# A change to a kernel

A Trainium2 kernel in raw Bass. Each change is traced through the code before it is run; then its result is given, and at the end why.

## The inputs

From the reference program:

~~~python
D_MODEL = 1024
BATCH = 1
SEQ = 512
DEPTH = 2
N_MIXERS = 2
N_LAYERS_A = (DEPTH + 1) // 2
N_LAYERS_B = DEPTH // 2
FOX_HEADS = 16
FOX_HEAD_DIM = D_MODEL // FOX_HEADS
Q_BLOCK = 128
FOX_IN = 4 * D_MODEL + FOX_HEADS
RET_HEADS = 4
RET_QK_DIM = D_MODEL // RET_HEADS
RET_V_DIM = 2 * D_MODEL // RET_HEADS
RET_CHUNK = 128
RET_IN = 2 * RET_HEADS * RET_QK_DIM + 2 * RET_HEADS * RET_V_DIM
N_GROUPS = 4
EXPERTS_PER_GROUP = 8
N_EXPERTS = N_GROUPS * EXPERTS_PER_GROUP
TOP_K = 2
EXPERT_FF = D_MODEL // 2
MOE_BLOCK = 128
EPS = 1e-6
NEG_INF = -1e30
ROPE_BASE = 10000.0
F32 = jnp.float32
GRID_W = 64
CTX_LEN = 256
ROPE_THETA = 10000.0
NORM_EPS = 1e-6
HEAD_DIM = 64
A_HEADS = 8
A_KV_HEADS = 2
A_WINDOW = 128
A_BLOCK = 128
B_HEADS = 8
B_Q_LORA = 384
B_KV_LORA = 256
B_NOPE = 64
B_ROPE = 32
B_V = 64
B_BLOCK = 128
C_HEADS = 16
C_KH = 8
C_KW = 16
A_WIDTH = A_HEADS * HEAD_DIM
A_KV_WIDTH = A_KV_HEADS * HEAD_DIM
B_WIDTH = B_HEADS * B_V
AB_MIX = A_WIDTH + B_WIDTH
def setup_inputs(seed=0):
    out = dict(first_inputs(seed))
    for name, value in second_inputs(seed + 1).items():
        if name != "x":
            out[name + "_2"] = value
    return out
def setup_inputs(seed=0):
    import zlib
    import numpy as np
    out = dict(_drawn_inputs(seed))
    spreads = {}
    factors = {'ret_gn_gain': 5.112,
     'norm_mix': 3.351,
     'router_group_b': 4.847,
     'router_expert_b': 5.041,
     'norm_final': 2.852,
     'ctx_2': 2.843,
     'ada_b_2': 7.329,
     'norm_g_2': 8.0,
     'a_sink_2': 8.0,
     'b_q_norm_g_2': 8.0,
     'b_w_uq_2': 4.763,
     'b_kv_norm_g_2': 8.0,
     'c_rpb_2': 7.887}
    for name, (base, spread) in spreads.items():
        noise = np.random.default_rng([zlib.crc32(name.encode()), seed]).standard_normal(out[name].shape)
        drawn = base * np.exp(spread * noise) if base else spread * noise
        out[name] = __import__('jax').numpy.asarray(drawn.astype(out[name].dtype))
    for name, factor in factors.items():
        out[name] = (out[name] * factor).astype(out[name].dtype)
    return out
~~~

## The kernel

This version passes the check below. Parts that the changes do not touch are left out, as marked.

~~~python
from contextlib import ExitStack
import numpy as np
import concourse.bass as bass
from concourse import mybir
F32 = mybir.dt.float32
U32 = mybir.dt.uint32
ALU = mybir.AluOpType
ACT = mybir.ActivationFunctionType
AXX = mybir.AxisListType.X
P = 128
D = 1024
KC = D // P
SEQ, CTX = 512, 256
NT, NCT = SEQ // P, CTX // P
NTA = NT + NCT
BANK = 512
# ... lines 17 to 19 left out
RET_H, RET_DK, RET_DV = 4, 256, 512
N_GROUPS, PER_GROUP = 4, 8
NE = N_GROUPS * PER_GROUP
NR = N_GROUPS + NE
FF = 512
BR = 64
# ... lines 26 to 30 left out
B_QK = B_NOPE + B_ROPE
# ... lines 32 to 34 left out
LATE = 2
C_ID, C_CAUSAL, C_ANTI, C_ONES, C_BEFORE = 0, 128, 256, 384, 512
C_IOTA, C_BASE, C_WIN = 640, 672, 704
C_COSA, C_SINA, C_COSB, C_SINB = 768, 896, 1024, 1088
# ... lines 39 to 45 stand in the diff
    i, j = np.arange(P)[:, None], np.arange(P)[None, :]
# ... lines 47 to 66 left out
        for at, fn in ((at_cos, np.cos), (at_sin, np.sin)):
            c[:, at:at + NT * 2 * n] = fn(ang).astype(f).reshape(NT, P, 2 * n).transpose(1, 0, 2).reshape(P, -1)
    half = RET_DK // 2
# ... lines 70 to 75 left out
def vectors(inputs):
    def columns(x):
        x = np.asarray(x)
# ... lines 79 to 85 stand in the diff
    v[:, V_END + 48:] = np.asarray(inputs["a_sink_2"])[0]
# ... lines 87 to 90 left out
    at = GRID - 1 - n // 2
    wide[:, :, at:at + n] = rpb
    return np.stack([wide[:, :, GRID - 1 - q:2 * GRID - 1 - q] for q in range(GRID)], 1)
def build(nc, io):
    ctx = ExitStack()
    with ctx:
# ... lines 97 to 99 left out
        def sem(name):
            if name not in sems:
                sems[name] = ctx.enter_context(nc.semaphore(name))
            return sems[name]
        def dram(name, shape):
            return nc.dram_tensor(name, shape, F32, kind="Internal").ap()
        H = sb("H", [P, NT, D])
        HC = sb("HC", [P, NCT, D])
        XT = sb("XT", [P, KC, NTA * P])
        ring = sb("ring", [P, RING, SLOT])
        cst = sb("cst", [P, C_ALL])
        cols = sb("cols", [P, P])
        modc = sb("modc", [P, 2, 24, 2])
        amod = sb("amod", [P, 2, KC, 2])
# ... lines 114 to 119 left out
        s2 = rt[:, 10, 0:64].rearrange("p (a b) -> p a b", a=4)
# ... lines 121 to 134 left out
        ident = cst[:, C_ID:C_ID + P]
        ones = cst[:, C_ONES:C_ONES + P]
        def bank(i, n=BANK, p=P):
            return psum[0:p, i * BANK:i * BANK + n]
# ... lines 139 to 148 left out
            def __init__(self, name):
                self.sem, self.n = sem(name), 0
# ... lines 151 to 154 left out
            def then(self, eng, ins):
                self.on(ins)
                eng.wait_ge(self.sem, self.n)
        dve_step = Count("dve_step")
# ... lines 159 to 183 left out
        timeline = []
# ... lines 185 to 187 left out
            def __init__(self, tag):
                self.tag, self.earlier = tag, [x for x in stages if self.kind and x.kind == self.kind]
                self.slack = {}
                stages.append(self)
                timeline.append(self)
# ... lines 193 to 195 left out
            def s(self, name):
                return sem(f"{self.kind or self.tag}_{name}")
            def at(self, name):
                return sum(x.totals().get(name, 0) for x in self.earlier)
            def till(self, name, k):
                return self.s(name), self.at(name) + k
# ... lines 202 to 259 left out
            dve.tensor_tensor(y, y, y0, ALU.mult).then_inc(stage.s("rstd"), 1)
# ... lines 261 to 269 left out
            def totals(self):
                return dict(squares=1, inv=1, root=1, rstd=1, rows_a=len(range(0, self.tiles, self.side)),
                            rows_v=self.tiles - len(range(0, self.tiles, self.side)),
                            turned=self.chunks, out_a=len(range(0, self.chunks, self.side)))
# ... lines 274 to 313 left out
        QUARTERS = (0, 0), (0, 1), (1, 0), (1, 1)
        class RawNorm(Stage):
            kind = "norm"
            shift = None
            def __init__(self, tag, gain, shift=None, diag=0):
                super().__init__(tag)
                self.gain, self.shift = gain, shift
# ... lines 321 to 334 stand in the diff
                for g in range(2):
# ... lines 336 to 342 left out
                for g in range(2):
                    pe.wait_ge(self.s("rstd"), self.at("rstd") + g + 1)
                    pe.wait_ge(self.s("rows_a"), self.at("rows_a") + 3 + g)
                    pe.matmul(bank(2 + g, 2 * P), ones, self.DIAG[:, g, :], start=True, stop=True).then_inc(self.s("spread"), 1)
            def take_turned(self, act):
# ... lines 348 to 367 stand in the diff
                    dve.tensor_tensor(self.DIAG[:, g, :].rearrange("p (t n) -> p t n", t=2), ident.unsqueeze(1).broadcast_to([P, 2, P]),
                                      r[:, 2 * g:2 * g + 2].unsqueeze(2).broadcast_to([P, 2, P]), ALU.mult).then_inc(self.s("rstd"), 1)
            def scale_columns(self, dve):
                for n, (g, h) in enumerate(QUARTERS):
# ... lines 372 to 384 stand in the diff
                    i = act.activation(self.junks[0], H[:, t, :], ACT.Square, accum_out=st[:, 0, t:t + 1])
                    if t < even[-1]:
                        act_step.then(act, i)
                i.then_inc(self.s("squares"), 1)
# ... lines 389 to 416 left out
        class Products(Stage):
            kind = "products"
            def totals(self):
# ... lines 420 to 429 stand in the diff
                self.jobs, self.count, self.banks, self.holder, self.width = [], {"v": 0, "a": 0, "p": 0}, 0, {}, width
                self.fills = 0
# ... lines 432 to 454 left out
            def taken(self, eng, j):
                eng.wait_ge(self.s("taken_" + j["eng"]), self.at("taken_" + j["eng"]) + j["k"])
# ... lines 457 to 466 left out
            def all_taken(self, eng):
                for who in "va":
                    eng.wait_ge(self.s("taken_" + who), self.at("taken_" + who) + self.count[who])
            def drains(self, eng, who, first=0, last=None):
                for j in self.jobs[first:last]:
                    if j["eng"] == who:
# ... lines 473 to 483 left out
                        j["take"](eng, [bank(b) for b in j["banks"]]).then_inc(self.s("taken_" + who), 1)
            def pool_sums(self, pool):
                if self.count["p"]:
# ... lines 487 to 492 stand in the diff
            def pool(self, pool):
                self.drains(pool, "p")
        def mm_T(u, at, k, n, cols_, x, tok, ntok, weights=Weights):
# ... lines 496 to 502 left out
        def mm_R(u, at, k, n, c0, width, x, t, weights=Weights):
# ... lines 504 to 517 left out
        def copy_out(side, dst, scale=None):
# ... lines 519 to 529 left out
            def take(eng, ps):
                return eng.activation(dst, ps[0][:, 0:dst.free_size()], func)
# ... lines 532 to 545 left out
        class Sevens:
            P1, U2, U3 = (XT[:, a:a + 2, SEQ:SEQ + 2 * P] for a in (2, 4, 6))
            def __init__(self, S, T1, T2, halves=None, split=()):
                self.S, self.T1, self.T2, self.split = S, T1, T2, split
                self.halves = halves or (XT[:, 0:4], XT[:, 4:8])
# ... lines 551 to 555 left out
            def token_sum(self, n):
                X, (S1, S2, S3, S4) = self.quarter, self.S
# ... lines 558 to 564 stand in the diff
                return Weights.view(u, 0, KC, 512)[:, 4 * h:4 * h + 4, 256 * m:256 * (m + 1)]
# ... lines 566 to 580 left out
            def fill(self, A, B, tokens_first, onto=False):
                def fill(pe, ps):
                    for i in range(2):
                        for c in range(4):
                            x, w = (A[:, c, i * P:(i + 1) * P], B[:, c, :]) if tokens_first else (B[:, c, i * P:(i + 1) * P], A[:, c, :])
                            m = pe.matmul(ps[0][:, 2 * P * i:2 * P * (i + 1)], x, w, start=(not onto and i == 0 and c == 0), stop=(c == 3),
# ... lines 587 to 593 stand in the diff
                was = lambda *names: [last[n] for n in names if n in last]
                def added(dst, src, plus):
                    return lambda dve: dve.tensor_tensor(dst, src, plus, ALU.add) if scale is None else \
                        dve.scalar_tensor_tensor(dst, src, scale, plus, ALU.mult, ALU.add)
# ... lines 598 to 605 stand in the diff
                def taker(s, m, plus):
# ... lines 607 to 614 stand in the diff
                    return take
# ... lines 616 to 619 left out
                        def take(act, ps):
                            for dst, part in out(s, m):
                                i = act.activation(dst, dst, func)
                            return i
# ... lines 624 to 663 left out
        def turned_whole(dst):
            return lambda s, m: [(dst[:, 2 * m:2 * m + 2, 256 * s:256 * (s + 1)], lambda x: x)]
        class OutProj(Stage):
            kind = "outproj"
            def totals(self):
                return dict(diag=len(self.gates()), spread=len(self.gates()), gate=len(self.gates()), filled=2 * self.tiles,
                            added=2 * self.tiles, summed=0 if self.layer is None else 2 * self.tiles)
# ... lines 671 to 684 left out
            def row(self, t):
                return H[:, t, :] if t < NT else HC[:, t - NT, :]
# ... lines 687 to 735 left out
                    pool.tensor_tensor(dst, self.tmp[:, n % 2, :], dst, ALU.add).then_inc(self.s("summed"), 1)
# ... lines 737 to 768 left out
            def totals(self):
                return dict(scored=self.units, max=self.units, exp=self.units, norm=self.units,
                            turned=self.first[-1], pt=self.first[-1], weighed=self.units // 2,
                            out=len(self.pairs), bias0=16 * self.heads * self.table,
                            bias1=16 * self.heads * self.table, banded=self.heads * self.table)
# ... lines 774 to 882 left out
                dve.tensor_scalar(p, p, sm[:, 2, n:n + 1], None, ALU.mult).then_inc(self.s("norm"), 1)
# ... lines 884 to 898 left out
                dve.tensor_scalar(p, p, sm[:, 2, n:n + 1], None, ALU.mult).then_inc(self.s("norm"), 1)
# ... lines 900 to 905 left out
            def diagonals(dve, ps):
                for c in range(KC):
                    i = dve.tensor_scalar(DIAG[:, c, :], ident, modc[:, layer, 16 + c, 0:1], None, ALU.mult)
                return i
# ... lines 910 to 987 left out
            def __init__(self, tag, layer, u, k, x, **more):
                super().__init__(tag, u, k, x, NT, **more)
                self.l = layer
                self.rows = region(2048, NT, D)
                self.after_last = (self.s("filled"), self.at("filled") + 2 * NT)
# ... lines 993 to 1340 left out
            def __init__(self, tag, on=(1, 6, 7)):
                super().__init__(tag, width=len(on), on=on)
# ... lines 1343 to 1347 left out
            def __init__(self, tag, counts):
                super().__init__(tag)
                self.counts = counts
            def totals(self):
                return self.counts
        class LaneHeads(Stage):
            kind = "attend"
            def totals(self):
                return dict(scored=16, max=16, exp=16, norm=16, turned=16, pt=16, weighed=16, out=8)
# ... lines 1357 to 1396 left out
                dve.tensor_scalar(rows[:, 1, :], HC[:, 1, :], s2[:, 3, 1:2], None, ALU.mult).then_inc(self.norm.s("rows_v"), 1)
# ... lines 1398 to 1416 left out
        class ContextMixing(ContextLane):
# ... lines 1418 to 1432 left out
                def unit(c0, n=256):
                    return CW.add((0, KC, n, w[:, c0:c0 + n]))
# ... lines 1435 to 1529 left out
                    dve.tensor_scalar(self.CQ[t], self.CQ[t], s2[:, 3, 4 + t:5 + t], None, ALU.mult).then_inc(self.lora.s("rows_v"), 1)
# ... lines 1531 to 1534 left out
                        dve.tensor_scalar(dst, src, gain, None, ALU.mult).then_inc(self.lora.s("out_v"), 1)
# ... lines 1536 to 1618 left out
                    dve.tensor_tensor(x, x, inv.unsqueeze(2).broadcast_to([P, NCT, CTX]), ALU.mult).then_inc(self.heads.s("norm"), 1)
# ... lines 1620 to 1694 left out
            def dve(self, dve, e, part):
                if part:
# ... lines 1697 to 1708 left out
                    if e == 27:
                        dve.wait_ge(self.s("kept"), 16 * 4)
# ... lines 1711 to 1716 stand in the diff
                act.dma_start(context_z, self.ZT).then_inc(self.s("kept"), 16)
            def stored(self, act):
                act.wait_ge(self.s("kept"), 16 * 7)
        class ContextValues(ContextLane):
            W0 = ContextLane.W0
            ZT, GATE, DIAG = region(W0, KC, CTX), region(W0 + 2048, D), region(W0 + 3072, KC, P)
            TMP, ROWS, JUNK = region(W0 + 4096, 2, 256), region(W0 + 4608, NCT, D), region(W0 + 6656, D)
# ... lines 1724 to 1738 left out
                        def take(dve, ps, q=q, t=t):
                            at, tmp = slice(256 * q, 256 * (q + 1)), self.TMP[:, t, :]
                            dve_step.then(dve, dve.tensor_tensor(tmp, ps[0][:, 0:256], self.GATE[:, at], ALU.mult))
                            return dve.tensor_tensor(HC[:, t, at], tmp, HC[:, t, at], ALU.add)
# ... lines 1743 to 1784 left out
                    act.dma_start(HC[:, 0, :], io["norm_final"].partition_broadcast(P)).then_inc(sem("second_gain"), 16)
# ... lines 1786 to 1789 left out
            def dve(self, dve, e, part):
                if not part:
                    return
                if e == self.FIRST:
                    for c in range(KC):
                        i = dve.tensor_scalar(self.DIAG[:, c, :], ident, modc[:, 0, 16 + c, 1:2], None, ALU.mult)
                    i.then_inc(self.s("diag"), 1)
# ... lines 1797 to 1800 left out
                    self.norm_dve(dve, self.ROWS)
# ... lines 1802 to 1807 stand in the diff
            def stored(self, act):
                act.wait_ge(self.s("kept"), 32)
        class Experts(Stage):
# ... lines 1811 to 1813 left out
# ... lines 1814 to 1819 stand in the diff
                self.l, self.after, self.route = layer, after, route
                self.slack = {(e, other): 1 for e in ("pe", "dve", "act") for other in done}
# ... lines 1822 to 1837 left out
# ... lines 1838 to 1843 stand in the diff
                return sem(f"{self.tag if name[:2] == 'x_' else self.kind}_{name}")
            def totals(self):
                slots = {f"ready{s}": 16 * sum(1 for v in range(3 * NE) if self.slot(v) == s) for s in range(self.SLOTS)}
                return dict(slots, gated=NE, upped=NE, downed=NE, turned=NE // 2, ht=NE, y=NE, xt=NE // 2, h=NE,
                            h_turned=NE, silu=NE, rows0=16 * (NE // 4 - 1), rows1=16 * NE // 4, stored0=16 * (NE - LATE) // 2, stored1=16 * (NE - LATE) // 2,
# ... lines 1849 to 1906 left out
            def stored(self, e):
                name = f"stored{e % 2}"
                return self.s(name), self.at(name) + 16 * (e // 2 + 1)
# ... lines 1910 to 1938 left out
            def pe(self, pe):
# ... lines 1940 to 1951 left out
                for e in range(NE):
                    if e == 0:
                        pe.wait_ge(*self.route.n("half_taken", 1))
# ... lines 1955 to 1959 left out
                    if e == 0:
# ... lines 1961 to 1978 stand in the diff
                        with pe.If(n > j):
                            pe.wait_ge(self.s("x_rows"), 16 * (j + 1))
                            pe.wait_ge(*self.summed(NT))
# ... lines 1982 to 1998 left out
            def weigh_late(self, pe):
                for t in range(NT):
# ... lines 2001 to 2010 stand in the diff
                                              self.route.LATE_GATE[:, t, e:e + 1], ALU.is_equal, ALU.mult)
                i.then_inc(self.s("late_placed"), 1)
            def lay_late(self, dve):
# ... lines 2014 to 2020 stand in the diff
# ... lines 2021 to 2027 left out
            def summed(self, n):
                return self.s("summed"), self.at("summed") + n
# ... lines 2030 to 2033 left out
            def take_ht(self, dve):
                return dve.tensor_copy(self.HT, bank(4, 4 * BR).rearrange("p (c t) -> p c t", c=4))
# ... lines 2036 to 2042 left out
            def dve(self, dve):
                for e in range(NE):
                    dve.wait_ge(self.s("silu"), self.at("silu") + e + 1)
                    self.hidden(dve).then_inc(self.s("h"), 1)
                    if e % 2 and e < NE - 1:
                        m = e // 2 + 1
# ... lines 2049 to 2056 stand in the diff
                    if e == NE - LATE - 2:
# ... lines 2058 to 2073 left out
            def act(self, act):
                def result(e):
                    act.wait_ge(self.s("downed"), self.at("downed") + e + 1)
                    if e >= 2:
                        act.wait_ge(*self.stored(e - 2))
                    act.activation(self.Y[e % 2], bank(5), ACT.Copy).then_inc(self.s("y"), 1)
# ... lines 2080 to 2091 stand in the diff
                    act.wait_ge(*self.stored(NE - LATE - 2 + half))
                    act.activation(self.Y[half], bank(self.LATE_BANKS[half]), ACT.Copy).then_inc(self.s("y"), 1)
# ... lines 2094 to 2139 left out
        class CombineNorm(RawNorm):
            JUNK = region(3 * NT * D, D)
            def __init__(self, tag, experts):
                super().__init__(tag, gain_cols(V_MIX + KC), diag=2 * NT * D)
                self.experts, self.lane = experts, experts.lane
                self.slack = {(e, other): 1 for e in ("pe", "dve", "act") for other in ("pe", "dve", "act")}
            def totals(self):
                return dict(super().totals(), squares=NT)
# ... lines 2148 to 2157 left out
            def dve(self, dve):
                ms, t_, y, r = (st[:, j, 0:NT] for j in range(4))
                dve.wait_ge(self.s("squares"), self.at("squares") + NT)
                dve_step.then(dve, dve.tensor_scalar(ms, ms, 1.0 / D, EPS, ALU.mult, ALU.add))
                root_of(dve, ms, y, t_, r)
# ... lines 2163 to 2213 stand in the diff
                self.half, self.z, self.c, self.nc_, self.tmp, self.QT, self.KT = half, z, c, nc_, tmp, QT, KT
                self.us, self.lead = (), 0
            def ds(self, name):
                return sem(f"decay_{name}")
            def sp(self, sp):
                for u in self.us:
                    Weights.load(sp, u)
                if not self.half:
# ... lines 2222 to 2230 stand in the diff
                    g = 8 * self.half + h
                    pool.dma_start(self.QT[64:65, h, :], self.c[g:g + 1, :]).then_inc(self.ds("laid"), 16)
                    pool.dma_start(self.KT[65:66, h, :], self.nc_[g:g + 1, :]).then_inc(self.ds("laid"), 16)
                if self.half:
                    route_weights(pool, 0)
                pool.wait_ge(self.ds("laid"), 16 * 16 * (self.half + 1))
# ... lines 2237 to 2270 left out
        class FetchingProducts(Products):
            pairs = ()
            norms = None
            def pool(self, pool):
                if self.norms:
# ... lines 2276 to 2285 stand in the diff
        def gain_cols(at):
            return lambda c: cols[:, at + c:at + c + 1]
# ... lines 2288 to 2308 left out
        def fox():
            QT, KT = region(12288, 8, SEQ), region(16384, 8, SEQ)
            V, GT = region(20480, NT, 512), region(22528, 4, SEQ)
            c, nc_, z, tmp = (region(24576 + 512 * i, SEQ) for i in range(4))
            bf = rt[:, 11, 16:17]
            norm = FirstNorm("n0", gain_cols(V_MIX))
            norm.slack = {(e, other): 1 for e in ("pe", "act", "dve", "pool") for other in done}
            w = io["fox_w_in"][0]
# ... lines 2317 to 2322 stand in the diff
            sevens = Sevens(quads[0:4], quads[4], quads[5])
            for g in range(2):
                p = FoxProducts(f"fox{g}", g, z, c, nc_, tmp, QT, KT)
                us, ms = [], []
# ... lines 2327 to 2383 left out
            def totals(self):
                return dict(scored=NT, decayed=NT, weighed=NT, squares=1, inv=1, root=1, rstd=1, normed=NT, gated=NT, turned=4, laid=2)
            def __init__(self, tag, h, inner, lead, first):
                super().__init__(tag)
                self.h, self.inner, self.lead, self.first = h, inner, lead, first
# ... lines 2389 to 2420 left out
                dve.tensor_copy(st[:, 0, 0:NT], R_MV[:, :, 1]).then_inc(self.s("squares"), 1)
# ... lines 2422 to 2449 left out
        def retention():
# ... lines 2451 to 2472 left out
            for h in range(RET_H):
# ... lines 2474 to 2482 left out
                use_units(p, *(u for u in (*qk, m0, uv, m1, ug, m2) if u is not None))
# ... lines 2484 to 2490 stand in the diff
                    sevens.begin(p).weight_sums(uv)
# ... lines 2492 to 2527 left out
                o = RouteProj("ro3", 1, u, 4, R_YT, **where) if last else OutProj(f"ro{h}", u, 4, R_YT, NT, **where)
# ... lines 2529 to 2535 stand in the diff
            if ctx_too:
                p.job(eng, mm_T(us, at, k, n, cs, x, SEQ, CTX), take_of(dst[:, SEQ:SEQ + CTX]), units=(us,),
                      release=(1,) if release else ())
        ZT_A, ZT_B = region(9216, 4, SEQ), region(24000, 4, SEQ)
        def mixer_a():
            QT, KT = region(12288, 8, SEQ), region(18432, 2, SEQ)
            V, ZT = region(19968, NTA, P), ZT_A
            QR, KR, TMP = region(0, NT, 512), region(2048, NT, P), region(2560, 4, 256)
            QSUM = region(17408, 2, 256)
# ... lines 2545 to 2550 left out
            uz = Weights.add((0, KC, 512, w[:, 768:1280]))
# ... lines 2552 to 2558 stand in the diff
                    pend.pop(0)()
            def turn_pairs(dve, s, m, sums, plus):
# ... lines 2561 to 2571 left out
                dve.tensor_tensor(dst[:, :, :, :, 0], tmp[0], tmp[1], ALU.subtract)
# ... lines 2573 to 2578 stand in the diff
                def later(t=t):
                    def take(eng, ps):
# ... lines 2581 to 2589 left out
            for t in range(NT):
# ... lines 2591 to 2599 left out
                def later(t=t, kr=kr, made=made):
                    def take(act, ps):
                        for g in range(2):
                            i = act.activation(KT[0:DH, g, t * P:(t + 1) * P], ps[0][g * DH:(g + 1) * DH, 0:P], ACT.Copy)
                        return i
# ... lines 2605 to 2613 stand in the diff
            def scores(h, i):
# ... lines 2615 to 2624 left out
            def __init__(self, tag, p, sides):
                super().__init__(tag)
                self.p, self.sides = p, sides
                self.items = [(k, t) for k in range(2) for t in range(NT)]
# ... lines 2629 to 2760 left out
                            def take(eng, ps):
                                src = ps[0][0:B_QK, :].rearrange("p (h t) -> p h t", h=4)
                                return eng.activation(dst[0:B_QK, :, t * P:(t + 1) * P], src, ACT.Copy, scale=sc or 1.0)
# ... lines 2764 to 2901 left out
~~~

## The check

Each version is built for the chip and then run in the instruction-level simulator with its race detector on. The run must end, and the outputs must be finite and agree with the reference within bounds. A version can fail by a data race, a semaphore race, a deadlock, NaN or inf, wrong values, a read of memory that it has not written, or a refusal by the build. The simulator fills memory that was never written with NaN and refuses most reads of bytes that still belong to an earlier tile.

## Change 1, to the kernel above

~~~diff
--- before.py
+++ after.py
@@ -39,7 +39,7 @@
 C_SLOT, C_TOKEN, C_VALUE, C_NONE = 1152, 1216, 1224, 1232
 C_ALL = 1240
 V_MIX, V_FFN, V_NG, V_C, V_CC, V_GN, V_BQ, V_BKV, V_FP = 0, 16, 32, 48, 56, 64, 80, 83, 88
-V_END = 104
+V_NF, V_END, V_GA = 104, 112, 112
 def constants():
     f = np.float32
     c = np.zeros((P, C_ALL), f)
@@ -79,7 +79,7 @@
         return x.reshape(-1, P).T
     v = np.zeros((P, V_END + 56), np.float32)
     for at, name in ((V_MIX, "norm_mix"), (V_FFN, "norm_ffn"), (V_NG, "norm_g_2"), (V_C, "c_2"), (V_CC, "c_ctx_2"),
-                     (V_GN, "ret_gn_gain"), (V_BQ, "b_q_norm_g_2"), (V_BKV, "b_kv_norm_g_2"), (V_END, "ada_b_2")):
+                     (V_GN, "ret_gn_gain"), (V_BQ, "b_q_norm_g_2"), (V_BKV, "b_kv_norm_g_2"), (V_NF, "norm_final"), (V_END, "ada_b_2")):
         x = columns(inputs[name])
         v[:, at:at + x.shape[1]] = x
     v[:, V_FP:V_FP + 2 * KC] = np.asarray(inputs["norm_ffn"]).reshape(2, P, KC).transpose(1, 0, 2).reshape(P, -1)
@@ -321,14 +321,14 @@
                 self.DIAG = region(diag, 2, 2 * P)
                 self.junks = region(diag + 1024, D), region(diag + 2048, D)
             def totals(self):
-                return dict(squares=1, turned=8, rows_a=8, rstd=2, spread=2, out_v=4, out_a=4 if self.shift else 0)
+                return dict(squares=1, turned=8, rows_a=8, rstd=2, spread=2, out_v=5 if self.shift else 4, out_a=3 if self.shift else 0)
             def row(self, t):
                 return H[:, t, :]
             def rows_there(self, pe, g):
                 pass
             def quarters(self):
-                name = "out_a" if self.shift else "out_v"
-                return [(self.s(name), self.at(name) + n + 1) for n in range(4)]
+                names = [("out_a", n + 1) for n in range(3)] + [("out_v", 5)] if self.shift else [("out_v", n + 1) for n in range(4)]
+                return [(self.s(name), self.at(name) + n) for name, n in names]
             def x(self, h, g):
                 return XT[:, 4 * h:4 * h + 4, 2 * P * g:2 * P * (g + 1)]
             def pe(self, pe):
@@ -348,20 +348,16 @@
                 for n in range(8):
                     g, j = divmod(n, 4)
                     act.wait_ge(self.s("turned"), self.at("turned") + n + 1)
-                    if self.shift:
-                        i = act.activation(XT[:, 2 * j:2 * j + 2, 2 * P * g:2 * P * (g + 1)],
-                                           bank(n).rearrange("p (c n) -> p c n", c=2), ACT.Copy)
-                    else:
-                        for c in (2 * j, 2 * j + 1):
-                            i = act.activation(XT[:, c, 2 * P * g:2 * P * (g + 1)], bank(n)[:, c % 2 * 2 * P:(c % 2 + 1) * 2 * P],
-                                               ACT.Copy, scale=self.gain(c))
+                    for c in (2 * j, 2 * j + 1):
+                        i = act.activation(XT[:, c, 2 * P * g:2 * P * (g + 1)], bank(n)[:, c % 2 * 2 * P:(c % 2 + 1) * 2 * P],
+                                           ACT.Copy, scale=self.gain(c))
                     i.then_inc(self.s("rows_a"), 1)
             def add_shift(self, act):
-                for n, (g, h) in enumerate(QUARTERS):
+                for n, (g, h) in enumerate(QUARTERS[:3]):
                     act.wait_ge(self.s("out_v"), self.at("out_v") + n + 1)
                     for c in range(4 * h, 4 * h + 4):
                         x = XT[:, c, 2 * P * g:2 * P * (g + 1)]
-                        i = act.activation(x, x, ACT.Identity, bias=self.shift(c))
+                        i = act.activation(x, x, ACT.Identity, bias=self.shift(c, c + 1))
                     i.then_inc(self.s("out_a"), 1)
             def diagonals(self, dve, r):
                 for g in range(2):
@@ -372,13 +368,12 @@
                     dve.wait_ge(self.s("spread"), self.at("spread") + g + 1)
                     dve.wait_ge(self.s("rows_a"), self.at("rows_a") + 4 * g + 2 * h + 2)
                     R = bank(2 + g, 2 * P)
-                    if self.shift:
-                        for c in range(4 * h, 4 * h + 4):
-                            x = XT[:, c, 2 * P * g:2 * P * (g + 1)]
-                            i = dve.scalar_tensor_tensor(x, x, self.gain(c), R, ALU.mult, ALU.mult)
-                    else:
-                        i = dve.tensor_tensor(self.x(h, g), self.x(h, g), R.unsqueeze(1).broadcast_to([P, 4, 2 * P]), ALU.mult)
-                    i.then_inc(self.s("out_v"), 1)
+                    dve.tensor_tensor(self.x(h, g), self.x(h, g), R.unsqueeze(1).broadcast_to([P, 4, 2 * P]), ALU.mult)\
+                        .then_inc(self.s("out_v"), 1)
+                if self.shift:
+                    dve.wait_ge(self.s("out_v"), self.at("out_v") + 4)
+                    dve.tensor_tensor(self.x(1, 1), self.x(1, 1), self.shift(4, 8).unsqueeze(2).broadcast_to([P, 4, 2 * P]), ALU.add)\
+                        .then_inc(self.s("out_v"), 1)
             def act(self, act):
                 even = range(0, NT, 2)
                 for t in even:
@@ -420,10 +415,11 @@
                 return dict(filled=self.fills, taken_v=self.count["v"], taken_a=self.count["a"], taken_p=self.count["p"], small=self.small)
             small = 0
             weights = Weights
-            gate = None
-            def behind(self, norm):
+            gate = lane = None
+            def behind(self, norm, lane=None):
+                self.lane = lane
                 self.gate = norm.quarters()
-                self.slack |= {(e, other): 1 for e in ("pe", "pool") for other in ("pe", "dve", "act")}
+                self.slack |= {(e, other): 1 for e in ("pe", "dve") for other in ("pe", "dve", "act")}
             def __init__(self, tag, width=8, on=None):
                 super().__init__(tag)
                 self.on = range(width) if on is None else on
@@ -487,6 +483,8 @@
                     self.drains(pool, "p")
                     pool.wait_ge(self.s("taken_p"), self.at("taken_p") + self.count["p"])
             def dve(self, dve):
+                if self.lane:
+                    self.lane.stored(dve)
                 self.drains(dve, "v")
             def act(self, act):
                 self.drains(act, "a")
@@ -558,7 +556,12 @@
                 dst, a, b, op = ((S1, X(0, 1), X(1, 1), ALU.add), (S2, S1, X(0, 0), ALU.subtract),
                                  (S3, X(0, 0), X(0, 1), ALU.subtract), (S4, X(1, 0), S2, ALU.subtract))[n - 1]
                 needs = {2: (1,), 4: (2,)}.get(n, ())
-                self.sums[n] = self.p.side("v", lambda dve, ps: dve.tensor_tensor(dst, a, b, op), needs=[self.sums[k] for k in needs])
+                gate = self.p.gate if n in (1, 3) else None
+                def take(dve, ps):
+                    if gate:
+                        dve.wait_ge(*gate[(3, 2)[n // 2]])
+                    return dve.tensor_tensor(dst, a, b, op)
+                self.sums[n] = self.p.side("v", take, needs=[self.sums[k] for k in needs])
             def wq(self, u, h, m):
                 if u in self.split:
                     return Weights.view(u, 2048 * m, KC, 256)[:, 4 * h:4 * h + 4, :]
@@ -587,7 +590,7 @@
                                           skip_group_check=True)
                     return m
                 return fill
-            def unit(self, u, tokens_first, out=None, scale=None, func=None, then=None, lead=False, hook=None, post=None, early=None, when=None):
+            def unit(self, u, tokens_first, out=None, scale=None, func=None, then=None, lead=False, hook=None, post=None, early=None):
                 p, X, S, w = self.p, self.quarter, self.S, lambda h, m: self.wq(u, h, m)
                 last = self.last
                 view = lambda ps: ps[0].rearrange("p (i n) -> p i n", i=2)
@@ -598,8 +601,6 @@
                 def copy_p1(act, ps):
                     return act.activation(self.P1, view(ps), ACT.Copy, scale=1.0 if scale is None else scale)
                 def take11(act, ps):
-                    if when:
-                        when(act)
                     for dst, part in out(0, 0):
                         i = act.activation(dst, part(view(ps)), func or ACT.Copy, scale=1.0 if scale is None else scale)
                     return i
@@ -607,8 +608,6 @@
                     if hook:
                         return lambda dve, ps: hook(dve, s, m, view(ps), plus)
                     def take(dve, ps):
-                        if when:
-                            when(dve)
                         for dst, part in out(s, m):
                             i = added(dst, part(view(ps)), part(plus))(dve)
                         return i
@@ -1711,6 +1710,8 @@
                         self.second[1].drains(dve, "v")
                 for step in self.steps(e, part):
                     self.attend_dve(dve, *step)
+            def taken_by(self, pe):
+                pe.wait_ge(*self.heads.till("out", self.HEADS // 2))
             def finished(self, act):
                 act.wait_ge(self.s("kept"), 16 * 6)
                 act.wait_ge(*self.heads.till("out", self.HEADS // 2))
@@ -1802,6 +1803,10 @@
                 if e == 14:
                     self.norm_out_dve(dve)
                 self.last.drains(dve, "v", *in_share(e, 15, 27, 16))
+                if e == 27:
+                    CombineNorms.gains(dve)
+            def taken_by(self, pe):
+                self.last.all_taken(pe)
             def finished(self, act):
                 self.last.all_taken(act)
                 act.dma_start(context_v_c, self.VC).then_inc(self.s("kept"), 16)
@@ -1814,6 +1819,7 @@
             YG = region(ARENA0 + SLOT, NT, 2, D)
             SUMS = (0, 2, 6, 4)
             LATE_BANKS = (5, 2)
+            BY_PE = 2
             def __init__(self, tag, layer, after, route, lane):
                 super().__init__(tag)
                 self.lane = lane
@@ -1838,6 +1844,7 @@
                 self.yb = y_dram.rearrange("(b p) (h n) -> b h p n", p=BR, h=2)
                 self.YX = x[:, 3072:3072 + BANK]
                 self.ST = self.XG[0][:, 0:NT * 3 * BR].rearrange("p (t r) -> p t r", t=NT)
+                self.OWN = self.XG[0][:, D - 2 * P:D - P], self.XG[0][:, D - P:D]
                 self.S = [self.XG[1][:, n * NT * P:(n + 1) * NT * P] for n in (1, 0)]
                 self.y_halves = y_dram.rearrange("r (h n) -> (r h) n", h=2)
             def s(self, name):
@@ -1961,18 +1968,19 @@
                         self.route.count(pe)
                     if e % 2 and e < NE - 1:
                         turn(e // 2 + 1)
-                    if e and not (self.l and e == NE - LATE):
+                    if e and e != NE - LATE:
                         down(e - 1)
                     self.lane.pe(pe, e, 0)
                     pe.wait_ge(self.s("h"), self.at("h") + e + 1)
                     self.turn_h(pe).then_inc(self.s("h_turned"), 1)
                     self.lane.pe(pe, e, 1)
-                    if self.l and e == NE - LATE - 1:
+                    if e == NE - LATE - 1:
                         down(e)
                     if e == NE - LATE:
                         self.turn_late(pe)
                 n = pe.value_load(ovn[0:1, 0:1], min_val=0, max_val=EXTRA)
                 down(NE - 1)
+                self.weigh_early(pe)
                 self.weigh_late(pe)
                 with pe.If(n > 0):
                     for j in range(EXTRA):
@@ -2001,10 +2009,21 @@
                     for half in range(2):
                         if t == 0:
                             pe.wait_ge(self.s("y"), self.at("y") + NE - LATE + half + 1)
-                        i = pe.matmul(bank(self.SUMS[t] + half), self.S[half][:, t * P:(t + 1) * P], self.Y[half], start=True, stop=True)
+                        i = pe.matmul(bank(self.SUMS[t] + half), self.S[half][:, t * P:(t + 1) * P], self.Y[half], start=(t != self.BY_PE),
+                                      stop=True, skip_group_check=True)
                     i.then_inc(self.s("late_weighed"), 1)
+            def weigh_early(self, pe):
+                t = self.BY_PE
+                self.lane.taken_by(pe)
+                pe.wait_ge(self.s(f"got{t}"), self.at(f"got{t}") + 16)
+                for half in range(2):
+                    for k in range(2):
+                        pe.matmul(bank(self.SUMS[t] + half), self.OWN[k], self.YG[:, t, k, half * BANK:(half + 1) * BANK],
+                                  start=(k == 0), stop=(k == 1))
             def place_late(self, dve):
                 dve.wait_ge(self.s("turned"), self.at("turned") + NE // 2 - 1)
+                for k in range(2):
+                    dve.tensor_scalar(self.OWN[k], ident, self.route.EARLY_GATES[:, k, self.BY_PE:self.BY_PE + 1], None, ALU.mult)
                 for t in range(NT):
                     for n, e in enumerate((0, 1, 0)):
                         i = dve.tensor_scalar(self.ST[:, t, n * BR:(n + 1) * BR], cst[:, C_SLOT:C_SLOT + BR], self.route.LATE_AT[:, t, e:e + 1],
@@ -2014,7 +2033,7 @@
                 dve.wait_ge(self.s("late_turned"), self.at("late_turned") + 1)
                 dve.tensor_copy(self.XG[1], psum[:, 2 * BANK:4 * BANK]).then_inc(self.s("late_laid"), 1)
             def collect_early(self, dve):
-                for t in range(NT):
+                for t in (x for x in range(NT) if x != self.BY_PE):
                     dve.wait_ge(self.s(f"got{t}"), self.at(f"got{t}") + 16)
                     for k in range(2):
                         i = dve.scalar_tensor_tensor(H[:, t, :], self.YG[:, t, k, :], self.route.EARLY_GATES[:, k, t:t + 1], H[:, t, :],
@@ -2049,8 +2068,9 @@
                         dve.wait_ge(self.s("turned"), self.at("turned") + m + 1)
                         self.take_x(dve, m, P).then_inc(self.s("xt"), 1)
                     self.lane.dve(dve, e, 0)
-                    dve.wait_ge(self.s("h_turned"), self.at("h_turned") + e + 1)
-                    self.take_ht(dve).then_inc(self.s("ht"), 1)
+                    if e < NE - 1:
+                        dve.wait_ge(self.s("h_turned"), self.at("h_turned") + e + 1)
+                        self.take_ht(dve).then_inc(self.s("ht"), 1)
                     if e == 0:
                         self.route.overflow(dve)
                     self.lane.dve(dve, e, 1)
@@ -2080,12 +2100,14 @@
                 for e in range(NE):
                     act.wait_ge(self.s("upped"), self.at("upped") + e + 1)
                     self.silu(act).then_inc(self.s("silu"), 1)
-                    if 0 < e < NE - LATE + (not self.l):
+                    if 0 < e < NE - LATE:
                         result(e - 1)
                     self.lane.act(act, e, 0)
                     self.lane.act(act, e, 1)
-                    if self.l and e == NE - LATE - 1:
+                    if e == NE - LATE - 1:
                         result(e)
+                act.wait_ge(self.s("h_turned"), self.at("h_turned") + NE)
+                act.activation(self.HT, bank(4, 4 * BR).rearrange("p (c t) -> p c t", c=4), ACT.Copy).then_inc(self.s("ht"), 1)
                 n = act.value_load(ovn[0:1, 0:1], min_val=0, max_val=EXTRA)
                 act.wait_ge(self.s("downed"), self.at("downed") + NE)
                 for half in range(2):
@@ -2163,51 +2185,50 @@
                 self.diagonals(dve, r)
                 self.scale_columns(dve)
         class CombineNorms(RawNorm):
-            Z = region(2 * NT * D, NT, D)
-            G, JUNK = HC[:, 0, :], region(13312, D)
+            JUNKS = region(2 * NT * D, NT, D)
+            G, GG = HC[:, 0, :], HC[:, 1, :]
             one, two = slice(0, NT), slice(NT, 2 * NT)
             def __init__(self, tag, experts):
-                super().__init__(tag, lambda c: amod[:, 0, c, 0:1], lambda c: modc[:, 0, c, 0:1], diag=NT * D)
+                super().__init__(tag, gain_cols(V_GA), lambda c, d: modc[:, 0, c:d, 0], diag=NT * D)
                 self.experts, self.lane = experts, experts.lane
                 self.slack = {(e, other): 1 for e in ("pe", "dve", "act") for other in ("pe", "dve", "act")}
             def totals(self):
-                return dict(super().totals(), squares=2 * NT, rows_v=NT)
-            def row(self, t):
-                return self.Z[:, t, :]
+                return dict(super().totals(), squares=NT)
             def rows_there(self, pe, g):
-                pe.wait_ge(self.s("rows_v"), self.at("rows_v") + 2 * g + 2)
+                pe.wait_ge(*self.experts.summed(2 * g + 2))
             def act(self, act):
-                for k in range(2):
-                    for t in range(NT):
-                        n = NT * k + t
-                        act.wait_ge(*((self.s("rows_v"), self.at("rows_v") + t + 1) if k else self.experts.summed(t + 1)))
-                        if n:
-                            act.wait_ge(self.s("squares"), self.at("squares") + n)
-                        act.activation(self.JUNK, (self.Z if k else H)[:, t, :], ACT.Square, accum_out=s2[:, 0, n:n + 1])\
-                            .then_inc(self.s("squares"), 1)
+                for t in range(NT):
+                    act.wait_ge(*self.experts.summed(t + 1))
+                    act.activation(self.JUNKS[:, t, :], H[:, t, :], ACT.Square, accum_out=s2[:, 0, t:t + 1]).then_inc(self.s("squares"), 1)
                 self.take_turned(act)
                 self.add_shift(act)
                 self.lane.stored(act)
+            @classmethod
+            def gains(cls, dve):
+                dve.wait_ge(sem("second_gain"), 16)
+                dve.tensor_tensor(cls.GG, cls.G, cls.G, ALU.mult)
+                dve_step.then(dve, dve.tensor_tensor(cols[:, V_GA:V_GA + KC], cols[:, V_NF:V_NF + KC], amod[:, 0, :, 0], ALU.mult))
             def dve(self, dve):
-                dve.wait_ge(sem("second_gain"), 16)
                 for t in range(NT):
-                    dve.wait_ge(*self.experts.summed(t + 1))
-                    dve.tensor_tensor(self.Z[:, t, :], H[:, t, :], self.G, ALU.mult).then_inc(self.s("rows_v"), 1)
-                dve.wait_ge(self.s("squares"), self.at("squares") + 2 * NT)
-                ms, both = s2[:, 0, self.one], s2[:, 0, self.two]
+                    dve.wait_ge(self.s("squares"), self.at("squares") + t + 1)
+                    x = self.JUNKS[:, t, :]
+                    i = dve.tensor_tensor_reduce(x, x, self.GG, 1.0, 0.0, ALU.mult, ALU.add, s2[:, 0, NT + t:NT + t + 1])
+                dve_step.then(dve, i)
+                ms, both, all_ = s2[:, 0, self.one], s2[:, 0, self.two], slice(0, 2 * NT)
                 dve_step.then(dve, dve.tensor_scalar(ms, ms, 1.0 / D, EPS, ALU.mult, ALU.add))
                 dve_step.then(dve, dve.tensor_scalar(s2[:, 1, self.two], ms, EPS, None, ALU.mult))
                 dve_step.then(dve, dve.scalar_tensor_tensor(both, both, 1.0 / D, s2[:, 1, self.two], ALU.mult, ALU.add))
-                root_of(dve, both, s2[:, 2, self.two], s2[:, 1, self.two], s2[:, 3, self.one])
-                self.diagonals(dve, s2[:, 3, self.one])
-                root_of(dve, ms, s2[:, 2, self.one], s2[:, 3, self.two], s2[:, 1, self.one])
+                root_of(dve, s2[:, 0, all_], s2[:, 2, all_], s2[:, 1, all_], s2[:, 3, all_])
+                self.diagonals(dve, s2[:, 3, self.two])
                 dve.nop().then_inc(sem("first_root"), 1)
                 self.scale_columns(dve)
             def scale_rows(self, pool):
                 pool.wait_ge(sem("first_root"), 1)
                 for t in range(NT):
-                    pool.tensor_scalar(H[:, t, :], self.Z[:, t, :], s2[:, 1, t:t + 1], None, ALU.mult).then_inc(sem("first_root"), 1)
-                pool.wait_ge(sem("first_root"), NT + 1)
+                    pool.tensor_scalar(H[:, t, :], H[:, t, :], s2[:, 3, t:t + 1], None, ALU.mult).then_inc(sem("first_root"), 1)
+                    pool.wait_ge(sem("first_root"), 2 * t + 2)
+                    pool.tensor_tensor(H[:, t, :], H[:, t, :], self.G, ALU.mult).then_inc(sem("first_root"), 1)
+                pool.wait_ge(sem("first_root"), 2 * NT + 1)
         class FoxProducts(Products):
             def __init__(self, tag, half, z, c, nc_, tmp, QT, KT):
                 super().__init__(tag)
@@ -2222,9 +2243,6 @@
                     clear_blocks(sp)
             def pool(self, pool):
                 self.pool_sums(pool)
-                pool.memset(self.QT[64:66, :, :], 1.0).then_inc(self.ds("ones"), 1)
-                pool.memset(self.KT[64:66, :, :], 1.0).then_inc(self.ds("ones"), 1)
-                pool.wait_ge(self.ds("ones"), 2 * self.half + 2)
                 if not self.half:
                     pool.wait_ge(self.ds("cum"), 1)
                 for h in range(8):
@@ -2276,10 +2294,11 @@
                     self.norms.lane.stored(pool)
                 self.pool_sums(pool)
                 pool.wait_ge(done["act"], place(self.tag))
-                if self.norms:
-                    self.norms.scale_rows(pool)
                 for dst, src in self.pairs:
                     pool.dma_start(dst, src).then_inc(self.s("fetched"), 16)
+                if self.norms:
+                    self.taken(pool, self.sums_made)
+                    self.norms.scale_rows(pool)
                 pool.wait_ge(*self.till("fetched", 16 * len(self.pairs)))
             def totals(self):
                 return dict(super().totals(), fetched=16 * len(self.pairs))
@@ -2317,6 +2336,9 @@
             def small(pool):
                 pool.dma_start(wr[:, :, 0:FOX_H], w[:, 4 * D:4 * D + FOX_H].rearrange("(c p) g -> p c g", p=P)).then_inc(sem("forget_w"), 16)
                 pool.dma_start(bf[0:FOX_H], io["fox_b_f"][0].unsqueeze(1)).then_inc(sem("forget_w"), 16)
+                for x in (QT, KT):
+                    pool.memset(x[64:66, :, :], 1.0).then_inc(sem("decay_ones"), 1)
+                pool.wait_ge(sem("decay_ones"), 2)
                 pool.wait_ge(sem("forget_w"), 32)
             norm.pool = small
             quads = [region(1024 * a, 4, 256) for a in range(6)]
@@ -2484,7 +2506,8 @@
                 if h == 0:
                     loads(p, (R_ROT, io["rot"]), (R_DEC, io["decay"]))
                     sevens.split += (qk[0],)
-                    p.behind(next(x for x in timeline if x.tag == "cb0"))
+                    cb0 = next(x for x in timeline if x.tag == "cb0")
+                    p.behind(cb0, cb0.lane)
                     sevens.begin(p).weight_sums(qk[0], tokens=True, eng="v")
                     queries_keys(p, qk[0], (p.s("small"), p.at("small") + 32), lambda: sevens.weight_sums(uv), True)
                 else:
@@ -2529,7 +2552,7 @@
                 o.slack = {("pe", "dve"): 1}
                 use_units(o, u)
         def mod_norms(layer):
-            RawNorm(f"m{layer}", lambda c: amod[:, layer, c, 0:1], lambda c: modc[:, layer, c, 0:1], diag=18432)
+            RawNorm(f"m{layer}", lambda c: amod[:, layer, c, 0:1], lambda c, d: modc[:, layer, c:d, 0], diag=18432)
         def tok_T(p, us, at, k, n, cs, x, dst, take_of, eng, ctx_too=True, release=False):
             p.job(eng, mm_T(us, at, k, n, cs, x, 0, SEQ), take_of(dst[:, 0:SEQ]), units=(us,),
                   release=(1,) if release and not ctx_too else ())
@@ -2552,7 +2575,7 @@
             use_units(p, uq, uk, uz)
             p.slack = {(e, "pool"): 1 for e in ("pe", "act", "dve")}
             p.norms = next(x for x in timeline if x.tag == "cb1")
-            p.behind(p.norms)
+            p.behind(p.norms, p.norms.lane)
             pend = []
             def flush(n):
                 while len(pend) > n:
@@ -2573,6 +2596,7 @@
                 return dve.tensor_tensor(dst[:, :, :, :, 1], tmp[2], tmp[3], ALU.add)
             quarters = {}
             sevens.begin(p).weight_sums(uq, tokens=True, eng="v")
+            p.sums_made = sevens.sums[4]
             sevens.unit(uq, True, hook=turn_pairs, post=lambda s, m, job: quarters.update({(s, m): job}),
                         then=lambda: sevens.weight_sums(uz), lead=True)
             for t in range(NT):
@@ -2605,9 +2629,7 @@
                     return p.job("a", turn([kr]), take, after=[made])
                 pend.append(later)
                 flush(NT)
-            def rows_scaled(eng):
-                eng.wait_ge(*p.till("fetched", 16 * len(p.pairs)))
-            sevens.unit(uz, False, turned_whole(ZT), func=ACT.Silu, when=rows_scaled)
+            sevens.unit(uz, False, turned_whole(ZT), func=ACT.Silu)
             flush(0)
             near = lambda i: [k for k in (i + 1, i - 1) if 0 <= k < NT]
             edge = lambda i: 384 - len(near(i)) * P
~~~

### Trace

1. Hunks in order.
- Column map: `V_NF, V_END, V_GA = 104, 112, 112`; `norm_final` joins the vectors.
- `RawNorm`: the gain moves to ACT's PSUM drain; quarter (1,1)'s shift moves to DVE as `out_v` 5; `out_a` falls to 3.
- `Products.behind`: DVE replaces Pool in the slack, and `lane.stored(dve)` is added.
- `token_sum`: sums 1 and 3 wait on gates 3 and 2. `when` disappears.
- Lanes: `taken_by` is added; `gains` runs at e = 27.
- `Experts`: tile 2's early sum moves to PE (banks 6, 7, `OWN`); the last `HT` copy goes to ACT; both layers use one order of downs.
- `CombineNorms`: Z disappears, with G squared in `HC[:,1]` and H scaled in place.
- Fox: the ones of QT and KT are set once, in the first norm's Pool program.
- Fetches go before `scale_rows`.

2. Column map. `cols` is 128 wide. `norm_final` fills 104..111 and `V_GA` 112..119, both inside. The vector array is 112+56 = 168 wide: `ada_b_2` at 112..159, the sink at 160..167. Does `V_GA` overwrite ada bias? `cols` is a separate 128-column tile and cannot hold all 168. The line that loads it is left out. By the time of `gains`, `amod` is already its operand, so the part of the modulation that makes `amod` has consumed its bias.

3. `RawNorm`. ACT drains bank n in two 256-column halves with `scale=self.gain(c)`, a [P,1] operand, legal from PSUM. DVE waits `rows_a` 2, 4, 6, 8 for the four quarters before multiplying by R; `spread` into bank 2 waits `rows_a` 3, so bank 2 is already drained. DVE then waits `out_v` 4 and adds `shift(4, 8)`, [P,4] broadcast to [P,4,256]. ACT's shifts wait `out_v` 1, 2, 3 and touch quarters 0, 1, 2 only. Increments: out_v 4+1, out_a 3, equal to `totals`.

4. Are the gates still sufficient for the sums? `quarters()` with a shift gives out_a 1, 2, 3, then out_v 5. The old list was monotone; this one is not: out_v 5 does not imply out_a 3, because DVE never waits for ACT's shifts. With X(h,g), sum 1 is X(0,1)+X(1,1), quarters 2 and 3, yet it waits only gate 3. Sum 3 reads quarters 0 and 2 and waits gate 2, out_a 3, which covers quarters 0 to 2. If sum 3 stands before sum 1 on DVE, everything is covered: after both, all four quarters are complete, including X(0,0) in sum 2 and X(1,0) in sum 4. If sum 1 stands first, quarter 2 is read unordered against ACT. The order of the calls lies in lines 566 to 580, left out. Gating 3 separately with an earlier gate is useful only where 3 comes first, since otherwise gate 3 would cover it for the unshifted norm. The printed lines do not establish the bad order.

5. DVE's earlier start. The norm's DVE work is in program order before the sums. DIAG's PE readers have finished by `spread`, and JUNKS at 8192..12288 were written by ACT before `squares`, which DVE waited on. The lane's stores from the arena are covered by `lane.stored(dve)`. No conflicting access is printed.

6. Tile 2 on PE. `ST` uses XG[0] columns 0..767; `OWN` uses 768..895 and 896..1023, disjoint. `OWN` is written before the ST writes whose last instruction increments `late_placed`; the wait in `turn_late` is not printed, though that function must already await ST. `weigh_early` waits the lane's drains, then `got2`. For each half, k = 0 starts the bank and k = 1 accumulates; `weigh_late` then adds with `start=False` for t = 2 only. The Trainium skill's PSUM page says a matmul without `first_mm` adds where the bit is set, and these columns were just written on all 128 partitions. `collect_early` visits 0, 1, 3, so tile 2 is not counted twice.

7. Last `HT`. DVE copies e = 0..30, ACT copies e = 31 after `h_turned` 32. PE runs `down(30)` before `turn_h(31)`, so HT's reader and DVE's thirty-first increment precede ACT's write. `ht` totals 31+1 = 32, with the two incrementing engines ordered. At e = 29 PE issues `down(28)`, then `down(29)` after the lane part; ACT gives result(28), then result(29); at e = 30 both skip. The counts agree.

8. `CombineNorms` values. With m1 = mean(x²)+EPS, the fused root needs mean(x²G²) + EPS·m1. The code forms exactly that in columns 4..7, using JUNKS·GG reduced per row; `root_of` runs on eight columns, and s2 has 16. Gain = norm_final × amod, R = second root: the product equals both norms. Squares total 4, one per tile. `tensor_tensor_reduce` in place reads and writes the same elements; the refusal of its operands is not shown.

9. `gains` at e = 27 waits `second_gain`, a DMA that ACT issues in the lane; its e is left out. It writes `HC[:,1]`, last read for the context norm, whose output is made by e = 14.

10. Scaling H on Pool. Could it precede PE's transposes? `taken(pool, sums_made)` waits sum 4, which follows all quarters and hence all transposes and squares. Counts: nop 1, then after the first operation of tile t 2t+2, and 9 at the end; these match. The Trainium skill's PSUM page warns that a nop's increment is no completion signal, yet sum 4 on DVE follows the rstd whose DIAG PE consumed, so s2 is complete. The removed `when` protected ZT against Z; Z no longer exists. Fetches now go first; their destinations are left out.

11. Ones. QT rows 64 and 65 become 1; c overwrites QT row 64 and nc overwrites KT row 65 in each half, so QT 65 and KT 64 remain 1 for both. `decay_ones` reaches 2 as waited. The first norm's scratch is not printed; the default `diag=0` lies at 0..3071, away from 12288..20479.

12. Weighing. The riskiest access is sum 1's read of quarter 2, closed by sum 3's wait for out_a 3 if that sum is issued first, an order not printed. All other counts, addresses and the algebra agree. The forecast is a pass, with a data race as the main alternative.

Verdict before the run: it passes the check (chance of passing: 63 in 100).

### Result

The version failed with a data race.

~~~text
RaceCondition: Single-core race (core 0)
READ(XT) without proper synchronization with prior op WRITE(XT) which is Activation instruction #575, but this READ is only synchronized with Activation instructions through #566.
Prior Instruction I-15422 : ACT Activation wait:S[norm_out_v]>=21 out=[dt.float32@XT_set+256:[[6144, 128], [1, 256]]] in=[dt.float32@XT_set+256:[[6144, 128], [1, 256]], dt.float32@modc_set:[[96, 128], [2, 1]], 1, 0] func=ActivationFunctionType.Identity 
Current Instruction I-19992 : DVE TensorTensor wait:S[norm_out_v]>=23 out=[dt.float32@arena_set+3584:[[26624, 128], [1, 1024]]] in=[dt.float32@XT_set+256:[[6144, 128], [768, 4], [1, 256]], dt.float32@XT_set+3328:[[6144, 128], [768, 4], [1, 256]]] op=AluOpType.add  update:S[products_taken_v]++1
~~~

## Trying a fix

Step 4 names it: the reader, waiting `norm_out_v` 23 (18 + 5), is sum 1; `XT` +256 and +3328 are quarters 2 and 3. ACT #575 waits 21, quarter 2's shift. A wait for `out_a` 3 before `out_v` 5 makes the last gate cover all four.

~~~diff
--- before.py
+++ after.py
@@ -373,4 +373,5 @@
                 if self.shift:
                     dve.wait_ge(self.s("out_v"), self.at("out_v") + 4)
+                    dve.wait_ge(self.s("out_a"), self.at("out_a") + 3)
                     dve.tensor_tensor(self.x(1, 1), self.x(1, 1), self.shift(4, 8).unsqueeze(2).broadcast_to([P, 4, 2 * P]), ALU.add)\
                         .then_inc(self.s("out_v"), 1)
~~~

DVE now passes ACT's three shifts before its own, so sum 1 and every user of the last gate come after all quarters. ACT's shifts need only `out_v` 1 to 3, already given, so no cycle arises, and no total changes. The next norm's ACT shifts follow later DVE increments, so the new wait should not race. What remains is a second fault hidden behind this one, in `scale_rows`, `weigh_early` or the reordered fetches. Chance of passing: 72 in 100.

The patched version passed the check.

The pass confirms the cause: with DVE waiting for `out_a` 3 before its last shift, the read is ordered. It cures the fault with more order than sum 1's read needs: that shift touches quarter 3 alone, and its overlap with ACT's shifts is given up. In `token_sum`, a wait for gate 2 in sum 1's `take` would order the read without holding the shift. Any reader in left-out lines that rests on the last gate of a norm with a shift alone and reads an earlier quarter would need such a wait too. The patched version was not run on a chip.

## Why change 1 failed

The deciding rule is in the code: of two counters raised by different engines, a count of one implies a count of the other only where its raise is ordered after the other's, by a wait of its raiser or by a chain of waits. Before the change every shifted quarter was an `out_a` count, raised by ACT alone in quarter order, and DVE was absent from the `slack` in `behind`; likely that held DVE back.

A chip is exposed too: the Trainium skill's architecture overview has engines running in parallel, ordered only by semaphores, so DVE may add unshifted values.

The trace in hindsight. Step 4 found the exact pair and the order that would race, then let the pass rest on the other order: "If sum 3 stands before sum 1 on DVE, everything is covered". Nothing printed established that order, and the failing run shows that no such wait had come before sum 1's read.

Its support, that a separate gate for sum 3 is "useful only where 3 comes first", argues from the unshifted norm and leaves aside its own finding that "out_v 5 does not imply out_a 3". With a shift, the second wait adds order whichever sum comes first, so it was no evidence for 3 first. The printed `take` gave sum 1 no wait covering X(0,1), and `needs` gave it no dependence on sum 3.

Step 10's claim that sum 4 "follows all quarters" leans on the same point: in the failing version the `needs` chain 4, 2, 1 carries only `out_v` 5, and whether sum 3 came before sum 4 on DVE is not printed. Its conclusion about H survives, since `out_v` 5 comes after all the transposes. Step 12 let the forecast rest on the same order, though it called it "an order not printed". Step 5's "No conflicting access is printed" was false as well: `add_shift` writes X(0,1) on ACT and `token_sum` reads it on DVE, and both are printed.

To carry over. When a list of gates comes to mix counters raised by different engines, check for each reader that the waits its engine has passed by then cover everything it reads; the last entry implies the earlier ones only where its raise is ordered after theirs, by a wait of its raiser or by a chain of waits.
